# A change to a kernel

A Trainium2 kernel in Tile. Each change is traced through the code before it is run; then its result is given, and at the end why.

## The inputs

From the reference program:

~~~python
D_MODEL = 1024
BATCH = 1
SEQ = 256
DEPTH = 1
MEM_LEN = 256
MEM_HEADS = 4
MEM_HEAD_DIM = D_MODEL // MEM_HEADS
A_HEADS = 8
A_HEAD_DIM = 64
A_WIDTH = A_HEADS * A_HEAD_DIM
MOBA_BLOCK = 256
MOBA_TOPK = 3
B_HEADS = 4
B_QK_DIM = 64
B_V_DIM = 2 * B_QK_DIM
B_QK_WIDTH = B_HEADS * 2 * B_QK_DIM
B_WIDTH = B_HEADS * B_V_DIM
MIX_WIDTH = A_WIDTH + B_WIDTH
IN_WIDTH = 3 * A_WIDTH + 2 * B_QK_WIDTH + B_WIDTH
IN_SPLITS = [A_WIDTH, 2 * A_WIDTH, 3 * A_WIDTH, 3 * A_WIDTH + B_QK_WIDTH, 3 * A_WIDTH + 2 * B_QK_WIDTH]
N_ATT_HEADS = A_HEADS + B_HEADS
REL_BUCKETS = 32
REL_MAX_DIST = 128
D_FF = -(-8 * D_MODEL // (3 * 256)) * 256
Q_BLOCK = 128
EPS = 1e-6
NEG_INF = -1e30
CTX_LEN = 256
GRID_W = 64
HG_HEADS = 4
HG_DK = 128
HG_DV = 128
HG_KEY_WIDTH = HG_HEADS * HG_DK
HG_WIDTH = HG_HEADS * HG_DV
HG_CHUNK = 16
CM_CHUNK = 128
CM_GROUPS = 4
CM_WIDTH = 512
CM_GROUP_DIM = CM_WIDTH // CM_GROUPS
ROWS_PER_CHUNK = CM_CHUNK // GRID_W
N_EXPERTS = 64
TOP_K = 8
TOPK_GROUPS = 4
def setup_inputs(seed=0):
    out = dict(first_inputs(seed))
    for name, value in second_inputs(seed + 1).items():
        if name != "x":
            out[name + "_2"] = value
    return out
def setup_inputs(seed=0):
    import zlib
    import numpy as np
    out = dict(_drawn_inputs(seed))
    spreads = {}
    factors = {'cross_norm_g': 6.343,
     'mem_norm_g': 5.256,
     'ctx_2': 5.607,
     'c_ctx_2': 4.809,
     'g_post_ffn_2': 3.995,
     'lb_logits_2': 5.882,
     'g_hgrn_out_2': 2.806,
     'cm_ln_b_2': 4.539}
    for name, (base, spread) in spreads.items():
        noise = np.random.default_rng([zlib.crc32(name.encode()), seed]).standard_normal(out[name].shape)
        drawn = base * np.exp(spread * noise) if base else spread * noise
        out[name] = jnp.asarray(drawn.astype(out[name].dtype))
    for name, factor in factors.items():
        out[name] = (out[name] * factor).astype(out[name].dtype)
    return out
~~~

## The kernel

This version passes the check below. Parts that the changes do not touch are left out, as marked.

~~~python
import math
from contextlib import ExitStack
import numpy as np
import concourse.bass as bass
import concourse.tile as tile
from concourse import mybir
F32 = mybir.dt.float32
F32R = mybir.dt.float32r
BF16 = mybir.dt.bfloat16
I32 = mybir.dt.int32
# ... lines 11 to 17 stand in the diff
NEG = -1e30
BUCKET_START = [16, 19, 21, 24, 27, 31, 35, 40, 46, 52, 59, 67, 77, 87, 99, 113]
# ... lines 20 to 27 left out
def const_arrays():
    oh = np.zeros((33, 384), np.float32)
# ... lines 30 to 37 left out
    ident = (u == j).astype(np.float32)
    anti = (u == 127 - j).astype(np.float32)
    upper = (u < j).astype(np.float32)
    slots = np.broadcast_to(np.arange(1, 65, dtype=np.float32), (128, 64))
    scol = (i % 64 + 1).astype(np.float32)[:, None]
# ... lines 43 to 66 left out
        self.src, self.a, self.kind, self.state = src, a, kind, 0
class Stream:
    def __init__(self, kb):
        self.kb = kb
# ... lines 71 to 75 left out
        self.hold = False
        self.ahead = 2
    def add(self, key, src, a, kind):
# ... lines 79 to 81 left out
        kb = self.kb
# ... lines 83 to 98 left out
        kb = self.kb
# ... lines 100 to 111 left out
    def get(self, key):
        assert self.keys[self.n_get] == key, (self.keys[self.n_get], key)
        self.n_get += 1
        self.pump()
        c = self.plan[self.n_get - 1]
        assert c.state == 2, (key, c.state, self.used, self.cap)
        return c
    def free(self, c):
        self.used -= 2 if c.kind == "conv" else 1
        c.raw = c.hi = c.lo = None
        self.pump()
# ... lines 123 to 139 left out
def body(nc, tc, A, OUT, ctx, dbg=None):
    kb = KB()
    kb.nc = nc
    V, S, PE, G = nc.vector, nc.scalar, nc.tensor, nc.gpsimd
    dbg = dbg or {}
    pg = ctx.enter_context(tc.tile_pool(name="pg", bufs=1))
    cp = ctx.enter_context(tc.tile_pool(name="cp", bufs=1))
    sm = ctx.enter_context(tc.tile_pool(name="sm", bufs=8))
# ... lines 148 to 150 left out
    def page(name, dt=F32):
        assert len(live) + st.used + 1 <= NP, (name, [n for n, _ in live.values()], st.used)
        t = raw_page(name, dt)
        live[id(t)] = (name, t)
        return t
    def rel(*ts):
        for t in ts:
            if isinstance(t, (list, tuple)):
                rel(*t)
            else:
                del live[id(t)]
        st.pump()
    def raw_page(name, dt=F32):
        return pg.tile([128, 2048], dt, tag="pg", name=name, bufs=NP)
    live = {}
    kb.live = live
    kb.page = raw_page
    st = Stream(kb)
# ... lines 169 to 175 stand in the diff
        if name in dbg:
# ... lines 177 to 185 stand in the diff
    W = {k: (A[k][0] if len(A[k].shape) == 3 else A[k]) for k in
         ["w_in", "w_out", "w_cq", "w_ck", "w_cv", "w_co", "w_gate", "w_up", "w_down", "w_ada_2", "w_in_2",
          "w_branch_a_2", "w_branch_b_2", "w_out_2", "w_shared_gu_2", "w_shared_down_2"]}
    for c0 in (512, 0, 1024):
        plan_cols("w_in", W["w_in"], c0)
    for c0 in (2048, 1536, 2560):
        plan_cols("w_in", W["w_in"], c0)
    for n in ("w_ck", "w_cv"):
        for c0 in (0, 512):
            plan_cols(n, W[n], c0)
    for c0 in (0, 512):
        plan_cols("w_out", W["w_out"], c0)
    for k in range(8):
        st.add(("ada", 0, k), W["w_ada_2"][k * 128:(k + 1) * 128, 0:2048][:, None, :], 1, "raw")
    for c0 in (0, 512):
        plan_cols("w_cq", W["w_cq"], c0)
    for k in range(8):
        st.add(("ada", 1, k), W["w_ada_2"][k * 128:(k + 1) * 128, 2048:4096][:, None, :], 1, "raw")
    for c0 in (0, 512):
        plan_cols("w_co", W["w_co"], c0)
    for k in range(8):
        st.add(("ada", 2, k), W["w_ada_2"][k * 128:(k + 1) * 128, 4096:6144][:, None, :], 1, "raw")
    for c0 in range(0, 2816, 256):
        plan_cols("w_gate", W["w_gate"], c0, 256)
        plan_cols("w_up", W["w_up"], c0, 256)
    plan_cols("w_down", W["w_down"], 0, 1024, 22)
    for c0 in (512, 1024, 1536):
        plan_cols("ctx", W["w_in_2"], c0)
    for c0 in (512, 1024, 0, 1536, 2560, 3072, 2048, 3584, 4096, 4608, 5120):
        plan_cols("w_in_2", W["w_in_2"], c0)
    for c0 in (0, 512):
        plan_cols("wa", W["w_branch_a_2"], c0, 512, 4)
        plan_cols("wb", W["w_branch_b_2"], c0, 512, 4)
    for c0 in (0, 512):
        plan_cols("w_out_2", W["w_out_2"], c0)
# ... lines 221 to 229 stand in the diff
    misc = cp.tile([128, 768], F32, name="misc")
    nc.scalar.dma_start(misc, A["c_misc"])
    st.pump()
    ident, anti, upper = misc[:, 0:128], misc[:, 128:256], misc[:, 256:384]
    slots, scol = misc[:, 384:448], misc[:, 448:449]
# ... lines 235 to 240 left out
    for key in ("mix_norm_g", "moba_out_g", "diff_subln_g", "cross_norm_g", "mem_norm_g", "ffn_norm_g",
                "final_norm_g", "g_pre_mix_2", "g_post_mix_2", "g_pre_ffn_2", "g_post_ffn_2", "c_2", "c_ctx_2",
                "g_hgrn_out_2", "cm_ln_g_2", "cm_ln_b_2"):
        a = A[key]
        n = a.shape[-1] // 128
        G.dma_start(rows[r:r + n, :], bass.AP(tensor=a.tensor, offset=a.offset, ap=[[128, n], [1, 128]]))
        COL[key] = (r, r + n)
        r += n
    G.dma_start(rows2[0:48, :], bass.AP(tensor=A["b_ada_2"].tensor, offset=A["b_ada_2"].offset,
                                       ap=[[128, 48], [1, 128]]))
    G.dma_start(rows2[48:64, :], bass.AP(tensor=A["lb_logits_2"].tensor, offset=A["lb_logits_2"].offset,
# ... lines 252 to 254 left out
    G.dma_start(oh, A["c_oh"])
    tab = cp.tile([33, 12], F32, name="tab")
    V.memset(tab, 1.0)
    G.dma_start(tab[0:32, :], A["rel_bias_table"])
    dl = cp.tile([128, 256], F32, name="dl")
    G.dma_start(dl, bass.AP(tensor=A["diff_lambda"].tensor, offset=A["diff_lambda"].offset, ap=[[0, 128], [1, 256]]))
    bsp = cp.tile([128, 4], F32, name="bsp")
    G.dma_start(bsp, A["b_spatial_2"][0])
    brow = cp.tile([128, 64], F32, name="brow")
# ... lines 264 to 273 stand in the diff
    V.tensor_copy(identr, ident)
    upperr = cp.tile([128, 128], BF16, name="upperr")
# ... lines 276 to 282 stand in the diff
        y = small("ny", n)
        V.tensor_scalar(y.bitcast(I32), v.bitcast(I32), 1, None, op0=OP.arith_shift_right)
        V.tensor_scalar(y.bitcast(I32), y.bitcast(I32), -1.0, 1597463007.0, op0=OP.mult, op1=OP.add)
        V.tensor_scalar(v, v, -0.5, None, op0=OP.mult)
        q = small("nq", n)
        for _ in range(3):
            V.tensor_mul(q, y, y)
# ... lines 290 to 309 stand in the diff
        return xs
    def split(hi, lo, src):
        S.activation(hi, src, AF.Copy)
        V.tensor_sub(lo, src, hi.bitcast(F32))
    def split_scaled(hi, lo, src, col):
        S.activation(hi, src, AF.Copy, scale=col)
        V.scalar_tensor_tensor(lo, src, col, hi.bitcast(F32), op0=OP.mult, op1=OP.subtract)
    def transposed(src, gcols, nk=8, bcols=None, full=None, split_=True):
# ... lines 318 to 320 left out
        for b in range(nk // 2):
            p = bank("tr")
            for k2 in range(2):
                for tt in range(2):
                    k = 2 * b + k2
                    PE.transpose(p[:, k2 * 256 + tt * 128:k2 * 256 + tt * 128 + 128],
                                 src[:, tt * w + k * 128:tt * w + k * 128 + 128], ident)
# ... lines 328 to 341 left out
    def mm3(out, l, r, start, stop, free=False):
        PE.matmul(out, l[0], r[0], start=start, stop=False, skip_group_check=free)
        PE.matmul(out, l[0], r[1], start=False, stop=False, skip_group_check=free)
        PE.matmul(out, l[1], r[0], start=False, stop=stop, skip_group_check=free)
# ... lines 346 to 364 left out
    def ts512(hT, key, c0, evac, kt=8):
# ... lines 366 to 368 left out
        for h in range(nh):
# ... lines 370 to 375 left out
            st.free(c)
            if h < nh - 1:
                yield
        for tt in range(2):
            evac(tt, bks[tt])
        yield
    bk = bank("cols")
    PE.transpose(bk[:, 0:128], rows, ident)
    PE.transpose(bk[:, 128:192], rows2, ident[0:64, 0:64])
# ... lines 385 to 387 left out
        a, b = COL[key]
        return [cols[:, i:i + 1] for i in range(a, b)]
# ... lines 390 to 396 stand in the diff
    V.tensor_mul(lt[:, 0:64], dl[:, 0:64], dl[:, 64:128])
    V.tensor_mul(lt[:, 64:128], dl[:, 128:192], dl[:, 192:256])
    l2 = small("l2", 2)
    V.tensor_reduce(l2, w3(lt, a=2), axis=AX.X, op=OP.add)
# ... lines 401 to 403 left out
    V.tensor_scalar(nlam, nlam, -(0.8 - 0.6 * math.exp(-0.3 * 0)), None, op0=OP.add)
    bv = bank("bv")
# ... lines 406 to 408 left out
    G.dma_start(bd, bvs)
    hank = [page("hank0"), page("hank1")]
    biasT = [page("biasA"), page("biasB")]
    for i, (h0, n) in enumerate(((0, 8), (8, 4))):
        G.dma_start(w3(hank[i][:, :n * 256], a=n),
# ... lines 414 to 437 left out
    st.cap = 8
# ... lines 439 to 441 left out
    def attention(diff, qk, v, bias, out_cols):
# ... lines 443 to 449 left out
        def qk_softmax(g):
# ... lines 451 to 454 left out
            for m in range(2):
# ... lines 456 to 464 left out
                for i, j in enumerate(js):
                    S.activation(s[:, i * sl:(i + 1) * sl], s[:, i * sl:(i + 1) * sl], AF.Exp, bias=mx[:, i:i + 1],
                                 accum_out=sums[:, tt * 8 + m * 4 + j:tt * 8 + m * 4 + j + 1])
        def trans(g):
# ... lines 469 to 480 left out
            for m in range(1 if diff else 2):
# ... lines 482 to 484 left out
                dst = s[:, 1024 + m * 512:1536 + m * 512]
# ... lines 486 to 502 left out
        def fin(tt):
            o = O.pop(tt)
            dst = mixed[:, tt * 1024 + out_cols:tt * 1024 + out_cols + 512]
            rs = small("rs", 8)
            sv = sums[:, tt * 8:tt * 8 + 8]
            if diff:
                V.reciprocal(rs[:, :4], sv[:, 0:4])
                V.tensor_mul(w3(dst, a=4), w3(o, a=4), rs[:, 0:4, None].to_broadcast([128, 4, 128]))
                sq = t2k("sq")
                V.tensor_mul(sq, dst, dst)
                ss = small("ss4", 4)
                V.tensor_reduce(ss, w3(sq, a=4), axis=AX.X, op=OP.add)
                y = newton(ss, 4, 128.0)
                V.tensor_mul(w3(dst, a=4), w3(dst, a=4), y[:, :, None].to_broadcast([128, 4, 128]))
            else:
                V.reciprocal(rs, sv)
                rs4 = rs.rearrange("p (m j) -> p j m", m=2)
                for m in range(2):
# ... lines 521 to 527 stand in the diff
            if i < ng:
                qk_softmax(i)
# ... lines 530 to 545 left out
    rel(hT)
    rel(qkA, biasT[0])
# ... lines 548 to 554 stand in the diff
    def evac_km(c0):
        def f(i, b):
# ... lines 557 to 566 left out
    st.cap = 10
# ... lines 568 to 574 left out
    for c0 in (0, 512):
# ... lines 576 to 588 left out
    def ada(i):
        b = bank("ada")
        for k in range(8):
            c = st.get(("ada", i, k))
            for j in range(4):
                PE.matmul(b[32 * j:32 * j + 32, :], silw[:, k, :], c.raw[:, j * 512:j * 512 + 512],
                          start=k == 0, stop=k == 7, skip_group_check=True, tile_position=(0, 32 * j))
            st.free(c)
            if k < 7:
                yield
        a = t2k("ada")
        V.tensor_copy(a, b)
        b2 = bank("adaT")
        for j in range(4):
            PE.transpose(b2[:, j * 128:j * 128 + 128], a[:, j * 128:j * 128 + 128], ident)
        b2v = b2.rearrange("p (b g r) -> p g b r", b=4, g=4)
        V.tensor_add(mod[:, 16 * i:16 * i + 16].rearrange("p (g b) -> p g b", g=4), b2v[:, :, :, 0],
                     cols[:, 128 + 16 * i:128 + 16 * i + 16].rearrange("p (g b) -> p g b", g=4))
        if i == 0:
# ... lines 608 to 615 stand in the diff
    qc = page("qc")
# ... lines 617 to 620 left out
    for c0 in (0, 512):
        run_all(ws512(hT, "w_cq", c0, evac_qc(c0)))
    rel(hT)
    qcv, kmv, vmv = w3(qc, a=8), w3(kmT, a=8), w3(vm, a=2)
    PTc = page("PTc")
    def cross():
        P = {}
        for tt in range(2):
            for hp in range(2):
                b = bank("cl")
# ... lines 631 to 649 left out
        for tt in range(2):
            for hp in range(2):
# ... lines 652 to 657 left out
                dst = PTv[:, hp * 2:hp * 2 + 2, :, tt * 128:tt * 128 + 128]
                src = b.rearrange("p (h m t) -> p h m t", h=2, m=2)
                if hp:
                    V.tensor_copy(dst, src)
                else:
                    S.activation(dst, src, AF.Copy)
        yield
        kb.oT = (page("oh", F32R), page("ol", F32R))
        for c2 in range(4):
            b = bank("co")
# ... lines 668 to 676 left out
    for c0 in (0, 512):
        run_all(ts512(kb.oT, "w_co", c0, evac_res(c0)))
# ... lines 679 to 686 stand in the diff
    hv = [w3(h, a=8) for h in hT]
    act = [[], []]
    st.cap = 9
    def ffn_in():
        for u in range(11):
            if u % 4 == 0:
                act[0].append(page("ah", F32R))
                act[1].append(page("al", F32R))
            bks = []
            for n in ("w_gate", "w_up"):
                c = st.get((n, u * 256, 0))
                wv = [w3(x, a=8) for x in (c.hi, c.lo)]
                b = bank(n)
# ... lines 700 to 703 left out
                st.free(c)
# ... lines 705 to 725 left out
    for tt in range(2):
# ... lines 727 to 761 left out
    nc.gpsimd.dma_start(glf[:, :1536], A["c_gl"])
# ... lines 763 to 775 stand in the diff
    sctx = sst[:, 0:1024].rearrange("p (d h v) -> p d h v", d=2, h=4)
# ... lines 777 to 789 stand in the diff
            o = slice(tt * 1024 + d * 512, tt * 1024 + d * 512 + 512)
# ... lines 791 to 806 left out
    for d in range(2):
        kmat = glc[:, d, 5 if d == 0 else 4, :]
        for tt in range(2):
            b = bank("ec")
            other = (d == 0 and tt == 0) or (d == 1 and tt == 1)
            src = [(kmat, tt)] + ([(onesr, 1 - tt)] if other else [])
# ... lines 813 to 833 left out
    st.cap = 6
# ... lines 835 to 859 left out
        for tt in range(2):
# ... lines 861 to 867 left out
    st.cap = 5
# ... lines 869 to 882 left out
    def gla():
        for hp in range(2):
# ... lines 885 to 888 left out
            for d in range(2):
# ... lines 890 to 927 left out
                for n, L in enumerate((64, 32, 16)):
# ... lines 929 to 932 left out
                    dst = half(gl_, kh) if L > 16 else half(zt[d], kh)
# ... lines 934 to 972 left out
        kb.o = [bank("o0"), bank("o1")]
# ... lines 974 to 986 left out
        kb.osb = page("osb")
        for tt in range(2):
            S.activation(kb.osb[:, tt * 512:tt * 512 + 512], kb.o[tt], AF.Copy)
        kb.o = None
        osb = kb.osb[:, 0:1024]
        sq = kb.osb[:, 1024:2048]
        V.tensor_mul(sq, osb, osb)
        ss = small("ss8", 8)
        V.tensor_reduce(ss, w3(sq, a=8), axis=AX.X, op=OP.add)
        y = newton(ss, 8, 128.0)
        V.tensor_mul(w3(osb, a=8), w3(osb, a=8), y[:, :, None].to_broadcast([128, 8, 128]))
# ... lines 998 to 1001 left out
    G.dma_start(w3(wsp, a=4), A["w_spatial_2"][0].rearrange("g p q -> p g q"))
# ... lines 1003 to 1022 left out
        for tt in range(2):
# ... lines 1024 to 1033 left out
        for tt in range(2):
# ... lines 1035 to 1048 left out
    st.cap = 9
# ... lines 1050 to 1054 left out
    for tt in range(2):
# ... lines 1056 to 1063 left out
    st.cap = 9
# ... lines 1065 to 1075 left out
    for c0 in (0, 512):
        run_all(ts512(aT, "wa", c0, evac_a(c0), kt=4))
        run_all(ts512(bT, "wb", c0, evac_b(c0), kt=4))
    rel(aT, bT, gates)
    yT = transposed(yp, None)
    yo = page("yo")
    def evac_y(c0):
        def f(tt, b):
            S.activation(yo[:, tt * 1024 + c0:tt * 1024 + c0 + 512], b, AF.Copy)
        return f
# ... lines 1086 to 1126 stand in the diff
        other = gsv[:, tt, None, :].to_broadcast([128, 8, 8])
        V.tensor_tensor(cmp_[:, tt], other, me, op=OP.is_gt)
        V.tensor_tensor(eq_[:, tt], other, me, op=OP.is_equal)
        V.tensor_mul(eq_[:, tt], eq_[:, tt], w3(grp, a=8))
    V.tensor_add(cmp_, cmp_, eq_)
    V.tensor_reduce(gm_, cmp_.rearrange("p t g o -> p (t g) o"), axis=AX.X, op=OP.add)
# ... lines 1133 to 1150 stand in the diff
        V.tensor_scalar(wt[:, tt], wt[:, tt], wsum[:, tt:tt + 1], 2.5, op0=OP.mult, op1=OP.mult)
    rb = bank("rk")
# ... lines 1153 to 1158 left out
    V.scalar_tensor_tensor(r1.rearrange("p a b -> p (a b)"), rb[:, 0:128], 1.0, msk.rearrange("p a b -> p (a b)"),
                           op0=OP.add, op1=OP.mult)
# ... lines 1161 to 1164 left out
    for i, lim in enumerate((64.5, 128.5, 192.5)):
# ... lines 1166 to 1168 left out
    nblk = cp.tile([1, 32], I32, name="nblk")
    V.tensor_copy(nblk, cn2[:, 1])
    rwT = cp.tile([64, 512], F32R, name="rwT")
    rwl = cp.tile([64, 256], F32R, name="rwl")
    tb_ = bank("rT")
    for tt in range(2):
        PE.transpose(tb_[0:64, tt * 128:tt * 128 + 128], r1[:, tt], ident)
        PE.transpose(tb_[0:64, 256 + tt * 128:256 + tt * 128 + 128], wt[:, tt], ident)
    S.activation(rwT, tb_[0:64, :], AF.Copy)
# ... lines 1178 to 1183 stand in the diff
    sb = [bank("s0"), bank("s1")]
    for h in range(2):
        c = st.get(("sgu", 0, h))
        wv = [w3(x, a=4) for x in (c.hi, c.lo)]
# ... lines 1188 to 1192 left out
        st.free(c)
    sf = t2k("sf")
    S.activation(sf, sb[0], AF.Silu)
    V.tensor_mul(sf, sf, sb[1])
    sfr = (t2k("sfh", F32R), t2k("sfl", F32R))
    split(sfr[0], sfr[1], sf)
    c = st.get(("sdown", 0, 0))
    wv = [w3(x, a=2) for x in (c.hi, c.lo)]
    for tt in range(2):
        for n in range(2):
            b = bank("sd")
# ... lines 1204 to 1206 left out
            S.activation(acc[:, tt * 1024 + n * 512:tt * 1024 + n * 512 + 512], b, AF.Copy)
    st.free(c)
    rel(h2T)
    st.cap = 10
    st.pump()
    accv = acc.rearrange("p (t n c) -> p t n c", t=2, n=2)
# ... lines 1213 to 1254 stand in the diff
                PE.matmul(b[64 * e:64 * e + 64, :], xe[:, k, x0 + 64 * e:x0 + 64 * e + 64],
                          w3(gu[e][k // 4].raw, a=4)[:, k % 4, :], start=k == 0, stop=k == 7,
                          skip_group_check=True, tile_position=(0, 64 * e))
# ... lines 1258 to 1341 stand in the diff
        V.tensor_add(xp[:, sl], xp[:, sl], acc[:, sl])
        nc.sync.dma_start(OUT[0, tt * 128:(tt + 1) * 128, :], xp[:, sl])
_INS = ['x', 'mem', 'mix_norm_g', 'w_in', 'moba_out_g', 'diff_lambda', 'diff_subln_g', 'w_out', 'rel_bias_table',
# ... lines 1345 to 1347 left out
        'w_spatial_2', 'b_spatial_2', 'w_branch_a_2', 'w_branch_b_2', 'w_out_2', 'w_router_2', 'b_router_2',
        'w_expert_gu_2', 'w_expert_down_2', 'w_shared_gu_2', 'w_shared_down_2']
def kernel(**inputs):
# ... lines 1351 to 1353 left out
    arrays, A = {}, {}
    for name, a in [(n, np.ascontiguousarray(inputs[n])) for n in _INS] + list(const_arrays().items()):
        arrays[f"in_{name}"] = a
        A[name] = nc.dram_tensor(f"in_{name}", a.shape, mybir.dt.from_np(a.dtype), kind="ExternalInput").ap()
    out = nc.dram_tensor("out", (1, T, D), F32, kind="ExternalOutput").ap()
# ... lines 1359 to 1362 left out
~~~

## The check

Each version is built for the chip and then run in the instruction-level simulator with its race detector on. The run must end, and the outputs must be finite and agree with the reference within bounds. A version can fail by a data race, a semaphore race, a deadlock, NaN or inf, wrong values, a read of memory that it has not written, or a refusal by the build. The simulator fills memory that was never written with NaN and refuses most reads of bytes that still belong to an earlier tile. Tile gives a tile its slot at its first write; tiles of one tag take their slots in the order in which the code first writes them, while other ready work may be reordered; a deadlock over slots is found when the kernel is built.

## Change 1, to the kernel above

~~~diff
--- before.py
+++ after.py
@@ -11,7 +11,7 @@
 AF = mybir.ActivationFunctionType
 OP = mybir.AluOpType
 AX = mybir.AxisListType
-NP = 20
+NP = 21
 T = 256
 D = 1024
 EPS = 1e-6
@@ -169,7 +169,7 @@
     def bank(name="bk"):
         return ps.tile([128, 512], F32, tag="ps", name=name, bufs=8)
     def t2k(name, dt=F32):
-        return sm.tile([128, 512], dt, tag="t2k", name=name, bufs=5)
+        return sm.tile([128, 512], dt, tag="t2k", name=name, bufs=4)
     def small(name, n, dt=F32, bufs=2):
         return sm.tile([128, n], dt, tag=f"{name}{n}", name=name, bufs=bufs)
     def dump(name, tl):
@@ -177,9 +177,9 @@
             nc.gpsimd.dma_start(dbg[name], tl)
     def w3(t, **kw):
         return t.rearrange("p (a b) -> p a b", **kw)
-    def plan_cols(name, w, c0, n=512, kt=8, kind="conv"):
+    def plan_cols(name, w, c0, n=512, kt=8, kind="conv", only=None):
         per = 2048 // n
-        for h in range(kt // per):
+        for h in range(kt // per) if only is None else (only,):
             src = bass.AP(tensor=w.tensor, offset=w.offset + h * per * 128 * w.shape[-1] + c0,
                           ap=[[w.shape[-1], 128], [128 * w.shape[-1], per], [1, n]])
             st.add((name, c0, h), src, per, kind)
@@ -221,9 +221,12 @@
     plan_cols("sgu", W["w_shared_gu_2"], 0)
     plan_cols("sdown", W["w_shared_down_2"], 0, 1024, 2)
     EGU, EDN = A["w_expert_gu_2"][0], A["w_expert_down_2"][0]
-    for e in range(64):
-        plan_cols(("gu", e), EGU[e], 0, 512, 8, "raw")
-        plan_cols(("dn", e), EDN[e], 0, 1024, 2, "raw")
+    for p in range(32):
+        for h in range(2):
+            for e in (2 * p, 2 * p + 1):
+                plan_cols(("gu", e), EGU[e], 0, 512, 8, "raw", h)
+        for e in (2 * p, 2 * p + 1):
+            plan_cols(("dn", e), EDN[e], 0, 1024, 2, "raw")
     xp = page("x")
     for tt in range(2):
         nc.scalar.dma_start(xp[:, tt * 1024:(tt + 1) * 1024], A["x"][0, tt * 128:(tt + 1) * 128, :])
@@ -264,10 +267,6 @@
     G.dma_start(brow, bass.AP(tensor=A["b_router_2"].tensor, offset=A["b_router_2"].offset, ap=[[0, 128], [1, 64]]))
     grp = cp.tile([128, 64], F32, name="grp")
     G.dma_start(grp, A["c_grp"])
-    wr = cp.tile([128, 8, 64], F32, name="wr")
-    G.dma_start(wr, A["w_router_2"][0].rearrange("(k p) e -> p k e", p=128))
-    ones = cp.tile([128, 128], F32, name="ones")
-    V.memset(ones, 1.0)
     zer = cp.tile([128, 512], BF16, name="zer")
     V.memset(zer, 0.0)
     identr = cp.tile([128, 128], F32R, name="identr")
@@ -276,7 +275,6 @@
     V.tensor_copy(upperr, upper)
     onesb = cp.tile([128, 128], BF16, name="onesb")
     V.memset(onesb, 1.0)
-    junk = [cp.tile([128, 1024], BF16, name=f"junk{i}") for i in range(2)]
     def newton(ss, n, dim):
         v = small("nv", n)
         V.tensor_scalar(v, ss, 1.0 / dim, EPS, op0=OP.mult, op1=OP.add)
@@ -290,20 +288,21 @@
             V.tensor_mul(q, q, v)
             V.scalar_tensor_tensor(y, q, 1.5, y, op0=OP.add, op1=OP.mult)
         return y
-    def sumsq(srcs):
+    def sumsq(srcs, junk):
         ss = small("ss", len(srcs))
-        for i, a in enumerate(srcs):
-            n = a.shape[-1]
+        for i, (a, j) in enumerate(zip(srcs, junk)):
             if i % 2 == 0:
-                S.activation(junk[0][:, :n], a, AF.Square, accum_out=ss[:, i:i + 1])
+                S.activation(j, a, AF.Square, accum_out=ss[:, i:i + 1])
             else:
-                V.scalar_tensor_tensor(junk[1][:, :n], a, 1.0, a, op0=OP.mult, op1=OP.mult,
-                                       accum_out=ss[:, i:i + 1])
+                V.scalar_tensor_tensor(j, a, 1.0, a, op0=OP.mult, op1=OP.mult, accum_out=ss[:, i:i + 1])
         return ss
-    def rstd2(src):
-        return newton(sumsq([src[:, 0:1024], src[:, 1024:2048]]), 2, 1024.0)
-    def scaled(src, rs, name="xs"):
+    def halves(t):
+        return [t[:, 0:1024], t[:, 1024:2048]]
+    def rstd2(src, junk):
+        return newton(sumsq(halves(src), halves(junk)), 2, 1024.0)
+    def normed(src, name="xs"):
         xs = page(name)
+        rs = rstd2(src, xs)
         for tt in range(2):
             V.tensor_scalar(xs[:, tt * 1024:(tt + 1) * 1024], src[:, tt * 1024:(tt + 1) * 1024],
                             rs[:, tt:tt + 1], None, op0=OP.mult)
@@ -390,7 +389,7 @@
     V.tensor_scalar(cols[:, COL["diff_subln_g"][0]:COL["diff_subln_g"][1]],
                     cols[:, COL["diff_subln_g"][0]:COL["diff_subln_g"][1]],
                     1.0 - (0.8 - 0.6 * math.exp(-0.3 * 0)), None, op0=OP.mult)
-    xs = scaled(xp, rstd2(xp))
+    xs = normed(xp)
     hT = transposed(xs, gcol("mix_norm_g"))
     rel(xs)
     lt = t2k("lt")[:, 0:128]
@@ -521,7 +520,7 @@
                     V.tensor_mul(dst.rearrange("p (j m d) -> p j m d", j=4, m=2)[:, :, m, :],
                                  o.rearrange("p (j m d) -> p j m d", j=4, m=2)[:, :, m, :],
                                  rs4[:, :, m, None].to_broadcast([128, 4, 64]))
-                y = newton(sumsq([dst]), 1, 512.0)
+                y = newton(sumsq([dst], [t2k("sq")]), 1, 512.0)
                 V.tensor_scalar(dst, dst, y[:, 0:1], None, op0=OP.mult)
         ng = len(groups)
         for i in range(ng + 2):
@@ -548,7 +547,7 @@
     memp = page("mem")
     for tt in range(2):
         nc.gpsimd.dma_start(memp[:, tt * 1024:(tt + 1) * 1024], A["mem"][0, tt * 128:(tt + 1) * 128, :])
-    ms = scaled(memp, rstd2(memp))
+    ms = normed(memp)
     mT = transposed(ms, gcol("mem_norm_g"))
     rel(memp, ms)
     kmT, vm = page("kmT"), page("vm")
@@ -608,8 +607,7 @@
             V.tensor_add(modc.rearrange("p (g b) -> p g b", g=4), b2v[:, :, :, 1],
                          cols[:, 128:144].rearrange("p (g b) -> p g b", g=4))
         yield
-    rs = rstd2(xp)
-    xs = scaled(xp, rs)
+    xs = normed(xp)
     run_all(ada(0))
     hT = transposed(xs, gcol("cross_norm_g"))
     rel(xs)
@@ -679,8 +677,7 @@
     rel(kb.oT)
     dump("x2", xp)
     st.cap = 9
-    rs = rstd2(xp)
-    xs = scaled(xp, rs)
+    xs = normed(xp)
     run_all(ada(2))
     hT = transposed(xs, gcol("ffn_norm_g"))
     rel(xs)
@@ -763,13 +760,13 @@
     V.tensor_copy(glp[:, 0:1536], glf[:, :1536])
     rel(glf)
     onesr = cp.tile([128, 128], F32R, name="onesr")
-    V.tensor_copy(onesr, ones)
+    V.tensor_scalar(onesr, ident, 0.0, 1.0, op0=OP.mult, op1=OP.add)
     lbr = page("lbr")
     rows_of(lbr, mc(40, 16))
     cx = page("cx")
     for tt in range(2):
         nc.gpsimd.dma_start(cx[:, tt * 1024:(tt + 1) * 1024], A["ctx_2"][0, tt * 128:(tt + 1) * 128, :])
-    cs = scaled(cx, rstd2(cx))
+    cs = normed(cx)
     cT = transposed(cs, mc(8), bcols=[modc[:, i:i + 1] for i in range(8)])
     rel(cx, cs)
     sst = page("sst")
@@ -777,13 +774,15 @@
     s1 = sst[:, 1024:2048].rearrange("p (d h v) -> p d h v", d=2, h=4)
     fgr = page("fgr")
     rows_of(fgr[:, 0:1024], gcol("final_norm_g"))
-    rs = rstd2(xp)
+    sq = page("sq")
+    rs = rstd2(xp, sq)
+    rel(sq)
     for tt in range(2):
         sl = slice(tt * 1024, tt * 1024 + 1024)
         V.scalar_tensor_tensor(xp[:, sl], xp[:, sl], rs[:, tt:tt + 1], fgr[:, 0:1024], op0=OP.mult, op1=OP.mult)
     rel(fgr)
     dump("x4", xp)
-    xs = scaled(xp, rstd2(xp))
+    xs = normed(xp)
     kcx, fcx, vcx = page("kcx"), page("fcx"), page("vcx")
     def evac_zc(d):
         def f(tt, b):
@@ -1086,41 +1085,55 @@
     for c0 in (0, 512):
         run_all(ts512(yT, "w_out_2", c0, evac_y(c0)))
     rel(yT, yp)
+    yp_ = page("sq")
     g1r = page("g1r")
     rows_of(g1r[:, 0:1024], mc(24))
-    rs = rstd2(yo)
+    rs = rstd2(yo, yp_)
+    rel(yp_)
     for tt in range(2):
         sl = slice(tt * 1024, tt * 1024 + 1024)
         V.scalar_tensor_tensor(yo[:, sl], yo[:, sl], rs[:, tt:tt + 1], g1r[:, 0:1024], op0=OP.mult, op1=OP.mult)
         V.tensor_add(xp[:, sl], xp[:, sl], yo[:, sl])
     rel(yo, g1r)
     dump("xlat", xp)
-    xs = scaled(xp, rstd2(xp))
+    xs = normed(xp)
     h2f = page("h2f")
     h2T = transposed(xs, mc(16), bcols=modl(24), full=h2f)
     xsr = (page("xsh", F32R), page("xsl", F32R))
     split(xsr[0], xsr[1], xs)
     rel(xs)
+    rt = page("rt")
+    rt_n = [0]
+    def rtile(*shape):
+        n = int(np.prod(shape))
+        t = rt[:, rt_n[0]:rt_n[0] + n]
+        rt_n[0] += n
+        if len(shape) == 1:
+            return t
+        names = "abcd"[:len(shape)]
+        return t.rearrange("p (" + " ".join(names) + ") -> p " + " ".join(names), **dict(zip(names, shape)))
+    wr = rtile(8, 64)
+    G.dma_start(wr, A["w_router_2"][0].rearrange("(k p) e -> p k e", p=128))
     h2v = w3(h2f, a=8)
     lb_ = bank("rt")
     for tt in range(2):
         for k in range(8):
             PE.matmul(lb_[:, tt * 64:tt * 64 + 64], h2v[:, k, tt * 128:tt * 128 + 128], wr[:, k, :],
                       start=k == 0, stop=k == 7)
-    sc = cp.tile([128, 2, 64], F32, name="sc")
+    sc = rtile(2, 64)
     S.activation(sc.rearrange("p a b -> p (a b)"), lb_[:, 0:128], AF.Sigmoid)
     rel(h2f)
-    sel = cp.tile([128, 2, 64], F32, name="sel")
+    sel = rtile(2, 64)
     V.tensor_add(sel, sc, brow[:, None, :].to_broadcast([128, 2, 64]))
-    m8 = cp.tile([128, 16, 8], F32, name="m8")
+    m8 = rtile(16, 8)
     for tt in range(2):
         for g in range(8):
             V.max(m8[:, tt * 8 + g, :], sel[:, tt, g * 8:g * 8 + 8])
-    gs = cp.tile([128, 16], F32, name="gs")
+    gs = rtile(16)
     V.tensor_add(gs, m8[:, :, 0], m8[:, :, 1])
-    gm_ = cp.tile([128, 16], F32, name="gm_")
-    cmp_ = cp.tile([128, 2, 8, 8], F32, name="cmp_")
-    eq_ = cp.tile([128, 2, 8, 8], F32, name="eq_")
+    gm_ = rtile(16)
+    cmp_ = rtile(2, 8, 8)
+    eq_ = rtile(2, 8, 8)
     gsv = gs.rearrange("p (t g) -> p t g", t=2)
     for tt in range(2):
         me = gsv[:, tt, :, None].to_broadcast([128, 8, 8])
@@ -1133,18 +1146,18 @@
     V.tensor_scalar(gm_, gm_, 3.5, NEG, op0=OP.is_gt, op1=OP.mult)
     V.tensor_add(sel.rearrange("p t (g e) -> p (t g) e", g=8), sel.rearrange("p t (g e) -> p (t g) e", g=8),
                  gm_[:, :, None].to_broadcast([128, 16, 8]))
-    rep = cp.tile([128, 2, 64], F32, name="rep")
-    t8 = cp.tile([128, 2, 8], F32, name="t8")
+    rep = rtile(2, 64)
+    t8 = rtile(2, 8)
     for tt in range(2):
         V.max(t8[:, tt], sel[:, tt])
         V.match_replace(rep[:, tt], t8[:, tt], sel[:, tt], 3.0e30)
-    msk = cp.tile([128, 2, 64], F32, name="msk")
+    msk = rtile(2, 64)
     V.tensor_scalar(msk, rep, 2.0e30, None, op0=OP.is_gt)
     mskb = cp.tile([128, 2, 64], BF16, name="mskb")
     V.tensor_copy(mskb, msk)
-    wt = cp.tile([128, 2, 64], F32, name="wt")
+    wt = rtile(2, 64)
     V.tensor_mul(wt, sc, msk)
-    wsum = cp.tile([128, 2], F32, name="wsum")
+    wsum = rtile(2)
     V.tensor_reduce(wsum, wt, axis=AX.X, op=OP.add)
     V.reciprocal(wsum, wsum)
     for tt in range(2):
@@ -1178,6 +1191,7 @@
     V.tensor_sub(rwl, tb_[0:64, 256:512], rwT[:, 256:512].bitcast(F32))
     dump("wt", wt.rearrange("p a b -> p (a b)"))
     dump("r1", r1.rearrange("p a b -> p (a b)"))
+    rel(rt)
     acc = page("acc")
     st.cap = 10
     hv = [w3(h, a=8) for h in h2T]
@@ -1213,42 +1227,41 @@
     xsv = [x.rearrange("p (t c) -> p t c", t=2) for x in xsr]
     A2, SH2 = mc(16), modl(24)
     selc = identr[0:64, 0:64]
-    def gather(oh_, n, name):
+    def gather(oh_, n, xe, d0, d1):
         per = 512 // n
-        xe_ = page(name)
-        xe = xe_[:, 0:8 * n]
-        for d0 in range(0, 8, per):
+        for d in range(d0, d1, per):
             b = bank("ga")
             for i in range(per):
                 o = b[:, i * n:(i + 1) * n]
                 s = 0
                 for tt in range(2):
                     for x in xsv:
-                        PE.matmul(o, x[:, tt, (d0 + i) * 128:(d0 + i) * 128 + 128], oh_[:, tt, :], start=s == 0,
+                        PE.matmul(o, x[:, tt, (d + i) * 128:(d + i) * 128 + 128], oh_[:, tt, :], start=s == 0,
                                   stop=s == 3)
                         s += 1
             for i in range(per):
-                dd = d0 + i
+                dd = d + i
                 if dd % 2:
                     V.tensor_scalar(xe[:, dd * n:(dd + 1) * n], b[:, i * n:(i + 1) * n], A2[dd], SH2[dd],
                                     op0=OP.mult, op1=OP.add)
                 else:
                     S.activation(xe[:, dd * n:(dd + 1) * n], b[:, i * n:(i + 1) * n], AF.Identity, scale=A2[dd],
                                  bias=SH2[dd])
-        return w3(xe, a=8), xe_
-    def slot_rows(p, sc_col):
+    gj = cp.tile([128, 256], BF16, name="gj")
+    def slot_rows(p, sc_col, gt=None):
         b = bank("sr")
         lhs = sm.tile([64, 128], F32R, tag="sel", name="sel", bufs=2)
         V.tensor_copy(w3(lhs, a=2), selc[:, 2 * p:2 * p + 2, None].bitcast(F32).to_broadcast([64, 2, 64]))
         PE.matmul(b, lhs, rwT, start=True, stop=False)
         PE.matmul(b[:, 256:512], lhs, rwl, start=False, stop=True)
-        gt = sm.tile([128, 256], F32R, tag="gt", name="gt", bufs=3)
+        if gt is None:
+            gt = sm.tile([128, 256], F32R, tag="gt", name="gt", bufs=3)
         V.tensor_scalar(gt, b[:, 0:256], sc_col, None, op0=OP.is_equal)
         ws = small("ws", 1, bufs=4)
-        V.scalar_tensor_tensor(junk[1][:, 0:256], b[:, 256:512], 1.0, gt.bitcast(F32), op0=OP.mult, op1=OP.mult,
+        V.scalar_tensor_tensor(gj, b[:, 256:512], 1.0, gt.bitcast(F32), op0=OP.mult, op1=OP.mult,
                                accum_out=ws)
         return gt, ws
-    def experts(xe, x0, gu, dn, ws):
+    def ex_up(xe, x0, gu):
         b = bank("gu")
         for k in range(8):
             for e in range(2):
@@ -1258,84 +1271,101 @@
         h = t2k("eh")[:, 0:256]
         S.activation(h, b[:, 0:256], AF.Silu)
         V.tensor_mul(h, h, b[:, 256:512])
-        bT_ = bank("ht")
+        return h
+    def ex_turn(h):
+        b = bank("ht")
         for f in range(2):
-            PE.transpose(bT_[:, f * 128:f * 128 + 128], h[:, f * 128:f * 128 + 128], ident)
+            PE.transpose(b[:, f * 128:f * 128 + 128], h[:, f * 128:f * 128 + 128], ident)
         hT_ = t2k("ehT")[:, 0:256]
-        V.tensor_copy(hT_, bT_[:, 0:256])
-        y = page("ey", F32R)
+        V.tensor_copy(hT_, b[:, 0:256])
+        return hT_
+    def ex_down(hT_, dn, ws, y):
         for n in range(2):
-            bd_ = bank("ed")
+            b = bank("ed")
             for f in range(2):
                 for e in range(2):
-                    PE.matmul(bd_[64 * e:64 * e + 64, :], hT_[:, f * 128 + 64 * e:f * 128 + 64 * e + 64],
+                    PE.matmul(b[64 * e:64 * e + 64, :], hT_[:, f * 128 + 64 * e:f * 128 + 64 * e + 64],
                               w3(dn[e].raw, a=2)[:, f, n * 512:n * 512 + 512], start=f == 0, stop=f == 1,
                               skip_group_check=True, tile_position=(0, 64 * e))
-            split_scaled(y[:, n * 512:n * 512 + 512], y[:, 1024 + n * 512:1024 + n * 512 + 512], bd_, ws)
-        return y
-    def combine(items):
+            split_scaled(y[:, n * 512:n * 512 + 512], y[:, 1024 + n * 512:1024 + n * 512 + 512], b, ws)
+    def combine(gt, y):
         for tt in range(2):
             for n in range(2):
                 b = bank("cb")
-                m = 2 * len(items)
-                i = 0
-                for gt, y in items:
-                    for part in range(2):
-                        PE.matmul(b, gt[:, tt * 128:tt * 128 + 128],
-                                  y[:, part * 1024 + n * 512:part * 1024 + n * 512 + 512], start=i == 0, stop=i == m - 1)
-                        i += 1
+                for part in range(2):
+                    PE.matmul(b, gt[:, tt * 128:tt * 128 + 128],
+                              y[:, part * 1024 + n * 512:part * 1024 + n * 512 + 512], start=part == 0, stop=part == 1)
                 V.tensor_add(accv[:, tt, n], accv[:, tt, n], b)
     def one_hot(e0, n, rowtile, name="oht"):
-        oht = sm.tile([128, 2, n * 64], F32R, tag=f"oht{n}", name=name, bufs=2 if n == 4 else 1)
+        oht = sm.tile([128, 2, n * 64], F32R, tag=f"oht{n}", name=name, bufs=1)
         for tt in range(2):
             V.tensor_tensor(w3(oht[:, tt], a=n), r1[:, tt, e0:e0 + n, None].to_broadcast([128, n, 64]),
                             rowtile[:, None, :].to_broadcast([128, n, 64]), op=OP.is_equal)
         return oht
     ovr = cp.tile([128, 64], F32, name="ovr")
     ovc = cp.tile([128, 1], F32, name="ovc")
+    xo, yo_ = page("xo"), page("yo", F32R)
+    gto = cp.tile([128, 256], F32R, name="gto")
     def overflow(p, gu, dn):
         oht = one_hot(2 * p, 2, ovr, "oho")
-        gt, ws = slot_rows(p, ovc)
-        xe, xep = gather(oht, 128, "xo")
-        y = experts(xe, 0, gu, dn, ws)
-        combine([(gt, y)])
-        rel(xep, y)
-    nxt, nxp = gather(one_hot(0, 4, slots), 256, "xe")
-    for bt in range(16):
-        xe, xp_ = nxt, nxp
-        for pi in range(2):
-            p = 2 * bt + pi
-            gt, ws = slot_rows(p, scol)
-            gu, dn = [], []
-            for e in (2 * p, 2 * p + 1):
-                gu.append([st.get((("gu", e), 0, h)) for h in range(2)])
-                dn.append(st.get((("dn", e), 0, 0)))
-            y = experts(xe, pi * 128, gu, dn, ws)
-            combine([(gt, y)])
-            rel(y)
-            rv = nc.values_load(nblk[0:1, p:p + 1], min_val=0, max_val=3)
-            st.hold = True
-            with tc.If(rv > 0):
-                V.tensor_scalar(ovr, slots, 64.0, None, op0=OP.add)
-                V.tensor_scalar(ovc, scol, 64.0, None, op0=OP.add)
-                overflow(p, gu, dn)
-                with tc.If(rv > 1):
-                    with tc.For_i(1, rv, 1):
-                        V.tensor_scalar(ovr, ovr, 64.0, None, op0=OP.add)
-                        V.tensor_scalar(ovc, ovc, 64.0, None, op0=OP.add)
-                        overflow(p, gu, dn)
-            st.hold = False
+        gt, ws = slot_rows(p, ovc, gto)
+        gather(oht, 128, xo, 0, 8)
+        ex_down(ex_turn(ex_up(w3(xo[:, 0:1024], a=8), 0, gu)), dn, ws, yo_)
+        combine(gt, yo_)
+    xe = page("xe")
+    gather(one_hot(0, 4, slots), 256, xe, 0, 8)
+    nsr = slot_rows(0, scol)
+    prev = None
+    nxt = oh_n = None
+    for p in range(32):
+        pi = p % 2
+        gt, ws = nsr
+        gu, dn = [[], []], []
+        for h in range(2):
             for e in range(2):
-                for c in gu[e]:
-                    st.free(c)
-                st.free(dn[e])
-            if pi == 0 and bt < 15:
-                nxt, nxp = gather(one_hot(4 * bt + 4, 4, slots), 256, "xe")
-        rel(xp_)
+                gu[e].append(st.get((("gu", 2 * p + e), 0, h)))
+        hh = ex_up(w3(xe, a=8), pi * 128, gu)
+        if prev:
+            combine(*prev)
+            rel(prev[1])
+        hT_ = ex_turn(hh)
+        if p < 30:
+            if pi == 0:
+                nxt = page("xe")
+                oh_n = one_hot(2 * p + 4, 4, slots)
+            gather(oh_n, 256, nxt, 4 * pi, 4 * pi + 4)
+        if p < 31:
+            nsr = slot_rows(p + 1, scol)
+        for e in range(2):
+            dn.append(st.get((("dn", 2 * p + e), 0, 0)))
+        y = page("ey", F32R)
+        ex_down(hT_, dn, ws, y)
+        prev = (gt, y)
+        rv = nc.values_load(nblk[0:1, p:p + 1], min_val=0, max_val=3)
+        st.hold = True
+        with tc.If(rv > 0):
+            V.tensor_scalar(ovr, slots, 64.0, None, op0=OP.add)
+            V.tensor_scalar(ovc, scol, 64.0, None, op0=OP.add)
+            overflow(p, gu, dn)
+            with tc.If(rv > 1):
+                with tc.For_i(1, rv, 1):
+                    V.tensor_scalar(ovr, ovr, 64.0, None, op0=OP.add)
+                    V.tensor_scalar(ovc, ovc, 64.0, None, op0=OP.add)
+                    overflow(p, gu, dn)
+        st.hold = False
+        for c in gu[0] + gu[1] + dn:
+            st.free(c)
+        if pi == 1:
+            rel(xe)
+            xe = nxt
+    combine(*prev)
+    rel(prev[1], xo, yo_)
     dump("acc", acc)
     g2r = page("g2r")
     rows_of(g2r[:, 0:1024], mc(32))
-    rs = rstd2(acc)
+    sq = page("sq")
+    rs = rstd2(acc, sq)
+    rel(sq)
     for tt in range(2):
         sl = slice(tt * 1024, tt * 1024 + 1024)
         V.scalar_tensor_tensor(acc[:, sl], acc[:, sl], rs[:, tt:tt + 1], g2r[:, 0:1024], op0=OP.mult, op1=OP.mult)
~~~

### Trace

1. Hunks in diff order.
   - `NP` 20→21; `t2k` `bufs` 5→4; `plan_cols` gains `only`.
   - The expert plan is regrouped by pair.
   - `wr`, `ones` and `junk` leave `cp`.
   - `sumsq`/`rstd2` take a scratch; `scaled` becomes `normed`.
   - Callers change; `fin` uses `t2k("sq")`; `onesr` comes from `ident`; `page("sq")` appears three times.
   - The router tiles move into one page `rt`.
   - `gather` takes a target and a range; `gj` is new; `slot_rows` takes `gt`; `experts` is split in three; `combine` takes one pair.
   - `oht4` gets one slot; `xo`, `yo_` and `gto` persist.
   - The expert loop is pipelined over `p`.

2. Space per partition. Growth is one page of 2048·4 = 8192, `gj` 512 and `gto` 1024, total 9728. Freed: `t2k` 2048, `wr` 2048, `ones` 512, `junk` 2·2048 = 4096, one `oht4` slot 2·256·4 = 2048, which is 10752 already. The router tiles free about 4 KiB more. The footprint shrinks, so there is no space refusal.

3. Plan against gets. For `p = 0` the plan adds (gu0,h0), (gu1,h0), (gu0,h1), (gu1,h1), dn0, dn1. The loop does `for h in range(2): for e in range(2): gu[e].append(st.get((("gu", 2 * p + e), 0, h)))`, then two `dn` gets: the same order. At `p = 17` the experts are 34 and 35, at `p = 31` 62 and 63. With `only=h` the offset still uses `h * per * 128`. `gu[e][k // 4]` holds h0 then h1. The key assertion holds.

4. Stream capacity. Six raw pages are held per pair and `st.cap = 10`; raw counts one in `free`. Six was also the old holding. The pump's body is left out, but all six are freed before the next pair's gets and `st.hold` covers only the conditional. Does the page assertion trip? Visible live pages are `xp`, `xsh`, `xsl`, `acc`, `xo`, `yo_`, `xe`, `nxt`, then one `ey`: 9. The old `ey` is dropped by `rel(prev[1])` before the new one. 9 + 10 = 19 of 21; the old overflow peak was 8 + 10 = 18 of 20. The slack is unchanged.

5. Other page peaks. `sq` beside `fgr` is one more than before, and `NP` rose by one; `kcx, fcx, vcx` with `xs` is a larger demand than `fgr` with `sq` at that place. `rt` comes after `rel(xs)`, so it takes the count `xs` had. The `sq` after `rel(yT, yp)` replaces released pages. At the tail the stream is empty.

6. Could `normed` corrupt `xs`? ScalarE writes squares to half 0 and VectorE to half 1, then `V.tensor_scalar(xs[...], src..., rs...)` overwrites both. `rs` depends on both accumulators, and Tile also orders the overwrites. The result reads `src`, never the scratch. In `fin`, `[t2k("sq")]` is 512 wide, as is `dst`; one source means the ScalarE branch. Closed.

7. Does `t2k` with four slots stall? The printed peaks are `sf`, `sfh`, `sfl` (three) and `eh`, `ehT` (two). The diff branch of `fin` already took an `sq` beside whatever attention holds, so the new one adds no greater kind of demand. Uses in left-out lines cannot be counted.

8. Removed names. Printed users of `junk`, `ones`, `scaled` and the one-argument `rstd2` are all edited. `onesr` = ident·0 + 1; `ident` is finite and loaded, so it is exactly one. Any use in left-out lines cannot be tested.

9. `rt` sum in elements: 512 + 128 + 128 + 128 + 16 + 16 + 128 + 128 + 128 + 16 + 128 + 128 + 2 = 1586 ≤ 2048. Slices are disjoint and contiguous, so `sc.rearrange("p a b -> p (a b)")` and the three-dimensional `cmp_` views work. `wr` is written by `G.dma_start(wr, ...)` before the matmul reads it. Last readers are the transposes of `wt` and the `r1` product with `msk`; `rel(rt)` stands after both. `r1` is not an `rtile`, since its definition is outside the diff, so later `one_hot` reads do not touch `rt`. `mskb` stays in `cp`.

10. `gather` ranges. For `n = 256`, `per = 2`: `(0,8)` gives d = 0, 2, 4, 6; `4*pi` gives 0, 2 then 4, 6. All 2048 columns of `nxt` are written before `xe = nxt`. For `n = 128`, `per = 4`: d = 0, 4, filling `xo[:, 0:1024]`, exactly what `w3(xo[:, 0:1024], a=8)` reads.

11. Loop trips.
   - `p = 0`: `xe` covers experts 0–3, `nxt` and `oh_n` use `e0 = 4`; `prev` is None.
   - `p = 1`: reads columns 128–255, combines pair 0, fills `nxt` 4–7, then `xe = nxt`.
   - `p = 28`: `e0 = 60`; `p = 29` completes it.
   - `p = 30, 31`: no gather; `nxt` is the current `xe`; `rel(xe)` at 31 runs once. `nsr` stops at 31.
   
   The last pair is combined after the loop. No pair is lost or doubled.

12. Slots in the loop. `oh_n` has one slot: its last reader is the gather of trip `p+1`, before the write at `p+2`. `gt` has three: at `slot_rows(p+1)` only p is still needed, because p−1 was combined. `ws1` has four: p, p+1 and an overflow one. PSUM banks are each drained before the helper ends, so eight are not held. No cycle appears.

13. Persistent overflow buffers. Is `xo`, `yo_` or `gto` read unwritten when the conditional is skipped? All reads lie inside `overflow`, after `gather`, both `split_scaled` halves (0–1023 and 1024–2047) and `slot_rows`. Their first write lies inside a conditional, as `ovr`'s does. Their two page slots stay counted until the last `rel`, so the first write finds space.

14. Order of sums. Overflow of p now adds to `acc` before the main `combine` of p; both are additions through `accv`, tracked by Tile. Only rounding order moves. `gj` is written only by VectorE and never read. GpSimd gets only an SBUF DMA, which is legal, and PSUM readers remain ScalarE and VectorE.

15. Forecast: no fault on printed lines. The riskiest access is the half-filled `nxt` across the conditional, closed by `gather(oh_n, 256, nxt, 4 * pi, 4 * pi + 4)` running on both trips before `xe = nxt`. The remaining doubt is `t2k` at four slots and removed names in unseen lines. A pass is expected.

Verdict before the run: it passes the check (chance of passing: 82 in 100).

### Result

The version passed the check.

## Why change 1 passed

A near version was refused by the build:

~~~text
ValueError: Not enough space for pool "sm" with 20.84375 kb per partition, max_allocated=0 in MemoryType.SB. There was 20.78125 kb per partition left
  Pool allocated at kernel.py:147
  line 1375, in kernel: with tile.TileContext(nc) as tc, ExitStack() as ctx:
~~~

From that version to this one (the hunks that bear on the fault; 15 others are left out):

~~~diff
--- before.py
+++ after.py
@@ -12,5 +12,5 @@
 OP = mybir.AluOpType
 AX = mybir.AxisListType
-NP = 20
+NP = 21
 T = 256
 D = 1024
@@ -170,5 +170,5 @@
         return ps.tile([128, 512], F32, tag="ps", name=name, bufs=8)
     def t2k(name, dt=F32):
-        return sm.tile([128, 512], dt, tag="t2k", name=name, bufs=5)
+        return sm.tile([128, 512], dt, tag="t2k", name=name, bufs=4)
     def small(name, n, dt=F32, bufs=2):
         return sm.tile([128, n], dt, tag=f"{name}{n}", name=name, bufs=bufs)
@@ -268,8 +268,4 @@
     grp = cp.tile([128, 64], F32, name="grp")
     G.dma_start(grp, A["c_grp"])
-    wr = cp.tile([128, 8, 64], F32, name="wr")
-    G.dma_start(wr, A["w_router_2"][0].rearrange("(k p) e -> p k e", p=128))
-    ones = cp.tile([128, 128], F32, name="ones")
-    V.memset(ones, 1.0)
     zer = cp.tile([128, 512], BF16, name="zer")
     V.memset(zer, 0.0)
@@ -280,5 +276,4 @@
     onesb = cp.tile([128, 128], BF16, name="onesb")
     V.memset(onesb, 1.0)
-    junk = [cp.tile([128, 1024], BF16, name=f"junk{i}") for i in range(2)]
     def newton(ss, n, dim):
         v = small("nv", n)
@@ -1105,4 +1103,16 @@
     split(xsr[0], xsr[1], xs)
     rel(xs)
+    rt = page("rt")
+    rt_n = [0]
+    def rtile(*shape):
+        n = int(np.prod(shape))
+        t = rt[:, rt_n[0]:rt_n[0] + n]
+        rt_n[0] += n
+        if len(shape) == 1:
+            return t
+        names = "abcd"[:len(shape)]
+        return t.rearrange("p (" + " ".join(names) + ") -> p " + " ".join(names), **dict(zip(names, shape)))
+    wr = rtile(8, 64)
+    G.dma_start(wr, A["w_router_2"][0].rearrange("(k p) e -> p k e", p=128))
     h2v = w3(h2f, a=8)
     lb_ = bank("rt")
@@ -1111,18 +1121,18 @@
             PE.matmul(lb_[:, tt * 64:tt * 64 + 64], h2v[:, k, tt * 128:tt * 128 + 128], wr[:, k, :],
                       start=k == 0, stop=k == 7)
-    sc = cp.tile([128, 2, 64], F32, name="sc")
+    sc = rtile(2, 64)
     S.activation(sc.rearrange("p a b -> p (a b)"), lb_[:, 0:128], AF.Sigmoid)
     rel(h2f)
-    sel = cp.tile([128, 2, 64], F32, name="sel")
+    sel = rtile(2, 64)
     V.tensor_add(sel, sc, brow[:, None, :].to_broadcast([128, 2, 64]))
-    m8 = cp.tile([128, 16, 8], F32, name="m8")
+    m8 = rtile(16, 8)
     for tt in range(2):
         for g in range(8):
             V.max(m8[:, tt * 8 + g, :], sel[:, tt, g * 8:g * 8 + 8])
-    gs = cp.tile([128, 16], F32, name="gs")
+    gs = rtile(16)
     V.tensor_add(gs, m8[:, :, 0], m8[:, :, 1])
-    gm_ = cp.tile([128, 16], F32, name="gm_")
-    cmp_ = cp.tile([128, 2, 8, 8], F32, name="cmp_")
-    eq_ = cp.tile([128, 2, 8, 8], F32, name="eq_")
+    gm_ = rtile(16)
+    cmp_ = rtile(2, 8, 8)
+    eq_ = rtile(2, 8, 8)
     gsv = gs.rearrange("p (t g) -> p t g", t=2)
     for tt in range(2):
@@ -1137,16 +1147,16 @@
     V.tensor_add(sel.rearrange("p t (g e) -> p (t g) e", g=8), sel.rearrange("p t (g e) -> p (t g) e", g=8),
                  gm_[:, :, None].to_broadcast([128, 16, 8]))
-    rep = cp.tile([128, 2, 64], F32, name="rep")
-    t8 = cp.tile([128, 2, 8], F32, name="t8")
+    rep = rtile(2, 64)
+    t8 = rtile(2, 8)
     for tt in range(2):
         V.max(t8[:, tt], sel[:, tt])
         V.match_replace(rep[:, tt], t8[:, tt], sel[:, tt], 3.0e30)
-    msk = cp.tile([128, 2, 64], F32, name="msk")
+    msk = rtile(2, 64)
     V.tensor_scalar(msk, rep, 2.0e30, None, op0=OP.is_gt)
     mskb = cp.tile([128, 2, 64], BF16, name="mskb")
     V.tensor_copy(mskb, msk)
-    wt = cp.tile([128, 2, 64], F32, name="wt")
+    wt = rtile(2, 64)
     V.tensor_mul(wt, sc, msk)
-    wsum = cp.tile([128, 2], F32, name="wsum")
+    wsum = rtile(2)
     V.tensor_reduce(wsum, wt, axis=AX.X, op=OP.add)
     V.reciprocal(wsum, wsum)
@@ -1237,4 +1248,5 @@
                     S.activation(xe[:, dd * n:(dd + 1) * n], b[:, i * n:(i + 1) * n], AF.Identity, scale=A2[dd],
                                  bias=SH2[dd])
+    gj = cp.tile([128, 256], BF16, name="gj")
     def slot_rows(p, sc_col, gt=None):
         b = bank("sr")
@@ -1286,5 +1298,5 @@
                 V.tensor_add(accv[:, tt, n], accv[:, tt, n], b)
     def one_hot(e0, n, rowtile, name="oht"):
-        oht = sm.tile([128, 2, n * 64], F32R, tag=f"oht{n}", name=name, bufs=2 if n == 4 else 1)
+        oht = sm.tile([128, 2, n * 64], F32R, tag=f"oht{n}", name=name, bufs=1)
         for tt in range(2):
             V.tensor_tensor(w3(oht[:, tt], a=n), r1[:, tt, e0:e0 + n, None].to_broadcast([128, n, 64]),
~~~

The tightest place was SBUF space. The near version's message says pool "sm" needed 20.84375 KB per partition with 20.78125 left: 64 bytes short. The rule comes from the message: a pool must fit in what the other pools leave.

From that version, `t2k` at `bufs=4` saves 2048 bytes and `oht4` at `bufs=1` saves 2048, so "sm" falls from 21344 to 17248 bytes. In `cp`, `wr` frees 2048, `ones` 512, the two `junk` tiles 4096 and the router tiles moved into `rt` 4296; `gj` takes 512. That is 10440 less in `cp`. `NP = 21` costs 8192. By nominal sizes the space left rises from 21280 to 23528, so "sm" fits with 6280 bytes over. The "sm" cuts alone would not pay for the new page: 21280 − 8192 = 13088 is below 17248 (not run).

The smaller storage stays sound. `rt` holds 1586 of 2048 elements. The single `oht4` slot is read by the gathers of one even and the next odd trip before `oh_n = one_hot(2 * p + 4, 4, slots)` writes it again.

On a chip. No chip run of this version is shown, and a pass in the simulator leaves that open.

The trace in hindsight. Step 2 decided it: growth of 8192 + 512 + 1024 = 9728 against 10752 freed before the router tiles, which add 4296. It compares with the kernel that already fitted, so no absolute total was needed. Steps 7 and 8 left open `t2k` at four slots and names in left-out lines; step 4 left the pump's body open. The pass settles these for the build and the simulator. Step 15 put the chief risk at `nxt` rather than at space, where the near version broke.

To carry over. When a change adds a page and persistent tiles to nearly full SBUF, add up each pool's gain and loss per partition in bytes, then check that every tile given fewer slots has had its last read before its next write.
